# A change to a kernel

A Trainium2 kernel in raw Bass. Each change is traced through the code before it is run; then its result is given, and at the end why.

## The inputs

From the reference program:

~~~python
D_MODEL = 1024
BATCH = 1
SEQ = 1024
DEPTH = 1
CHUNK = 64
Q_BLOCK = 128
FOX_HEAD_DIM = 64
FOX_WIDTH = D_MODEL // 2
FOX_HEADS = FOX_WIDTH // FOX_HEAD_DIM
MLSTM_HEAD_DIM = 128
MLSTM_WIDTH = D_MODEL - FOX_WIDTH
MLSTM_HEADS = MLSTM_WIDTH // MLSTM_HEAD_DIM
MIX_WIDTH = FOX_WIDTH + MLSTM_WIDTH
CONV_WIDTH = 4
D_FF = 2816
N_MOD = 9
EPS = 1e-6
IN_SIZES = (FOX_WIDTH, FOX_WIDTH, FOX_WIDTH, FOX_HEADS,
            MLSTM_WIDTH, MLSTM_WIDTH, MLSTM_WIDTH, MLSTM_WIDTH, MLSTM_HEADS, MLSTM_HEADS)
IN_COLS = sum(IN_SIZES)
kernel_name = 'hymba_fox_mlstm_macaron_adaln'
_drawn_inputs = setup_inputs
def setup_inputs(seed: int = 0) -> dict:
    key = jax.random.key(seed)
    ks = jax.random.split(key, 20)
    f32 = jnp.float32
    def dense(k, shape, fan_in):
        return jax.random.normal(k, shape, f32) * fan_in ** -0.5
    def small(k, shape, s=0.02):
        return jax.random.normal(k, shape, f32) * s
    L = DEPTH
    return {
        'x': jax.random.normal(ks[0], (BATCH, SEQ, D_MODEL), f32),
        'c': jax.random.normal(ks[1], (BATCH, D_MODEL), f32),
        'w_ada': dense(ks[2], (L, D_MODEL, N_MOD * D_MODEL), D_MODEL),
        'b_ada': small(ks[3], (L, N_MOD * D_MODEL)),
        'w_ffn1_in': dense(ks[4], (L, D_MODEL, 2 * D_FF), D_MODEL),
        'w_ffn1_out': dense(ks[5], (L, D_FF, D_MODEL), D_FF),
        'w_mix_in': dense(ks[6], (L, D_MODEL, IN_COLS), D_MODEL),
        'b_fox_f': jnp.linspace(1.0, 5.0, FOX_HEADS, dtype=f32)[None] + small(ks[7], (L, FOX_HEADS), 0.1),
        'b_m_i': small(ks[8], (L, MLSTM_HEADS), 0.1),
        'b_m_f': jnp.linspace(3.0, 6.0, MLSTM_HEADS, dtype=f32)[None] + small(ks[9], (L, MLSTM_HEADS), 0.1),
        'w_conv': dense(ks[10], (L, CONV_WIDTH, 2 * MLSTM_WIDTH), CONV_WIDTH),
        'b_conv': small(ks[11], (L, 2 * MLSTM_WIDTH)),
        'g_mhn': 1.0 + small(ks[12], (L, MLSTM_WIDTH)),
        'w_mix_out': dense(ks[13], (L, MIX_WIDTH, D_MODEL), MIX_WIDTH),
        'w_ffn2_in': dense(ks[14], (L, D_MODEL, 2 * D_FF), D_MODEL),
        'w_ffn2_out': dense(ks[15], (L, D_FF, D_MODEL), D_FF),
        'g_final': 1.0 + small(ks[16], (D_MODEL,)),
    }
def setup_inputs(seed=0):
    import zlib
    import numpy as np
    out = dict(_drawn_inputs(seed))
    spreads = {}
    factors = {'b_m_i': 64.0, 'b_conv': 8.0, 'g_mhn': 24.86, 'g_final': 2.836}
    for name, (base, spread) in spreads.items():
        noise = np.random.default_rng([zlib.crc32(name.encode()), seed]).standard_normal(out[name].shape)
        drawn = base * np.exp(spread * noise) if base else spread * noise
        out[name] = jnp.asarray(drawn.astype(out[name].dtype))
    for name, factor in factors.items():
        out[name] = (out[name] * factor).astype(out[name].dtype)
    return out
~~~

## The kernel

This version passes the check below. Parts that the changes do not touch are left out, as marked.

~~~python
from contextlib import ExitStack
import concourse.bass as bass
from concourse import mybir
F32 = mybir.dt.float32
F32R = mybir.dt.float32r
BF16 = mybir.dt.bfloat16
ALU = mybir.AluOpType
ACT = mybir.ActivationFunctionType
AX = mybir.AxisListType
P = 128
BANK = 512
EPS = 1e-6
NEG = -1e30
class Core:
    X, H_HI, H_LO = 0, 32, 64
# ... lines 16 to 25 left out
    def __init__(self, nc, ctx, x):
# ... lines 27 to 31 left out
        self.ident = self.sb("ident", [P, P])
# ... lines 33 to 38 left out
        self.bank = ctx.enter_context(nc.psum_tensor("bank", [P, 8, BANK], F32))
# ... lines 40 to 55 left out
class Norm:
    def __init__(self, core, tag, shift, scale1, junk, xn, first_bank, places=None, dve_tiles=(5, 7),
# ... lines 58 to 72 left out
        self.lo_done = s(f"{tag}_lo_done")
# ... lines 74 to 110 left out
    def turn(self, pe, t):
# ... lines 112 to 114 left out
        if t >= 2:
            pe.wait_ge(self.lo_done, 2 * (t - 2) + 2)
        for half in range(2):
            for k in range(4):
                mm = pe.transpose(c.bank[:, self.bank_of(t) + half, k * P:(k + 1) * P],
                                  self.xn[t][:, (4 * half + k) * P:(4 * half + k + 1) * P], c.ident[:, :])
# ... lines 121 to 129 left out
    def keep_lo(self, dve, t):
        for half in range(2):
            dve.wait_ge(self.hi_done, 2 * t + half + 1)
            dve.tensor_tensor(self._h(self.c.h_lo, t, half), self._turned(t, half),
                              self._h(self.c.h_hi, t, half).bitcast(F32),
                              ALU.subtract).then_inc(self.lo_done, 1)
# ... lines 136 to 146 left out
    def halve_dve(self, dve, t, hv, stored):
        for half in range(2):
            turned = self._turned(t, half)
            dve.wait_ge(self.hi_done, 4 * t + 2 * half + 2 if t < 4 else 2 * t + half + 9)
            if t < 4 or half:
                dve.tensor_tensor(self._h(self.c.h_lo, t, half), turned, self._h(self.c.h_hi, t, half).bitcast(F32),
                                  ALU.subtract).then_inc(self.lo_done, 1)
# ... lines 154 to 165 left out
    def turn_halved(self, pe, t, hv):
# ... lines 167 to 169 left out
        for half in range(2):
            if 2 <= t < 6:
                pe.wait_ge(self.lo_done, 2 * (t - 2) + half + 1)
            elif t >= 6:
                pe.wait_ge(hv.made[("t1", "t3")[half]], t - 5)
            for k in range(4):
                mm = pe.transpose(c.bank[:, self.bank_of(t) + half, k * P:(k + 1) * P],
                                  self.xn[t][:, (4 * half + k) * P:(4 * half + k + 1) * P], c.ident[:, :])
            mm.then_inc(self.turned, 1)
class HalvedInput:
    OF = {"p1": "b11", "p2": "b21", "p3": "b22", "p6": "t2", "p7": "t3", "p5": "t1", "p4": "t4"}
# ... lines 181 to 190 left out
    def start(self, tag, by_tile):
        s = self.c.sem
        cut = ("t1", "t2", "t3", "t4") if by_tile else self.OPS + ("b12",)
# ... lines 194 to 196 left out
        self.lo_done = {op: s(f"{tag}_{op}_lo_done") for op in cut}
# ... lines 198 to 218 left out
        h = self.c.h_lo
        return {"b11": h[:, k, 0:BANK], "b21": h[:, 4 + k, 0:BANK], "t3": h[:, k, BANK:2 * BANK],
                "b22": h[:, 4 + k, BANK:2 * BANK], "t1": self.t1_lo[:, k, :], "t2": self.t2_lo[:, k, :],
                "t4": self.t4_lo[:, k, :]}[op]
    def cut_hi(self, act, op, ready=None):
        for k in range(4):
            if op in self.made:
                self.wait_made(act, op, k)
            if ready is not None:
                act.wait_ge(ready, k + 1)
            act.copy(self.hi(op, k), self.source(op, k)).then_inc(self.hi_done[op], 1)
    def cut_lo(self, eng, op, after=None, ks=range(4)):
        for k in ks:
            eng.wait_ge(self.hi_done[op], k + 1)
            if after is not None:
                self.wait_made(eng, after, k)
            eng.tensor_tensor(self.lo(op, k), self.source(op, k), self.hi(op, k).bitcast(F32),
                              ALU.subtract).then_inc(self.lo_done[op], 1)
    def cut_plain_lo(self, dve, op, k):
        dve.wait_ge(self.hi_done[op], k + 1)
        dve.tensor_tensor(self.plain_lo(op, k), self.source(op, k), self.hi(op, k).bitcast(F32), ALU.subtract)\
            .then_inc(self.plain_lo_done[op], 1)
    def make_t1(self, dve, ready=None, ks=range(4)):
        for k in ks:
            if ready is not None:
                dve.wait_ge(ready, k + 1)
            dve.wait_ge(self.lo_done["b11"], k + 1)
            dve.tensor_tensor(self.source("t1", k), self.source("b12", k), self.source("b11", k),
                              ALU.subtract).then_inc(self.made["t1"], 1)
    def make_t2(self, dve, ready=None, ks=range(4)):
        for k in ks:
            if ready is not None:
                dve.wait_ge(ready, k + 1)
            dve.wait_ge(self.made["t1"], k + 1)
            dve.tensor_tensor(self.source("t2", k), self.source("b22", k), self.source("t1", k),
                              ALU.subtract).then_inc(self.made["t2"], 1)
    def make_t3(self, pool, ready=None):
        for k in range(4):
            if ready is not None:
                pool.wait_ge(ready, k + 1)
            pool.wait_ge(self.made["t1"], k + 1)
            pool.tensor_tensor(self.source("t3", k), self.source("b22", k), self.source("b12", k),
                               ALU.subtract).then_inc(self.made["t3"], 1)
    def make_t4(self, dve):
        for k in range(4):
            self.wait_made(dve, "t2", k)
            if not self.by_tile:
                dve.wait_ge(self.lo_done["b21"], k + 1)
            dve.tensor_tensor(self.source("t4", k), self.source("b21", k), self.source("t2", k),
                              ALU.subtract).then_inc(self.made["t4"], 1)
class InWeights:
# ... lines 270 to 275 stand in the diff
        self.skip = 1 if plain else 0
        if plain:
            self.extra = [core.at(f"{tag}_in_extra{i}", [P, BANK], core.G + 4 + 2 * i, F32R) for i in range(2)]
        self.steps = w_in.shape[2] // (4 * P)
        self.src = w_in.rearrange("a (k p) (g f b n) -> (a p) k g f b n", p=P, g=2, f=2, n=P)
        self.loaded = [core.kept_sem(f"{tag}_in_loaded{j}") for j in range(2)]
# ... lines 282 to 287 stand in the diff
    def after(self, b, p, g):
        return self.before(b) + 2 * self.order(b).index(p) + g + 1
    def load(self, sp, b):
        for g in range(2):
            for f in range(2):
                sp.dma_start(self.buf.raw_in[b % 2][:, g, f, :, :], self.src[:, :, g, f, b, :])\
                    .then_inc(self.loaded[b % 2], 16)
    def block(self, b, g, f, k):
        return self.buf.raw_in[b % 2][:, g, f, 4 * k:4 * k + 4, :].rearrange("p k n -> p (k n)")
    def source(self, b, m):
        if self.plain and b == 0:
            return self.block(0, m % 2, m // 2 % 2, m // 4)
        g, p = m % 2, self.order(b)[m // 2]
        return {"p1": self.block(b, g, 0, 0), "p2": self.block(b, g, 0, 1), "p6": self.block(b, g, 0, 0),
                "p7": self.block(b, g, 1, 0), "p5": self.buf.s1[:, g, :], "p3": self.block(b, g, 0, 1),
                "p4": self.block(b, g, 1, 1)}[p]
    def hi(self, q):
        i = q % self.R
        if self.plain and q == 7:
            return self.extra[0][:, :]
        return self.buf.ring_a_hi[:, i, :] if i < 3 else self.buf.ring_b[:, i - 3, 0, :]
    def lo(self, q):
        i = q % self.R
        if self.plain and q == 7:
            return self.extra[1][:, :]
        return self.buf.ring_a_lo[:, i, :] if i < 3 else self.buf.ring_b[:, i - 3, 1, :]
# ... lines 314 to 320 stand in the diff
        pool.wait_ge(self.summed, 8 * (b - self.skip) + 1 + g)
        pool.tensor_tensor(self.block(b, g, 1, 0), self.block(b, g, 0, 0), self.block(b, g, 1, 0),
                           ALU.subtract).then_inc(self.summed, 1)
    def sum13(self, pool, b):
        for g in range(2):
            self.sum1(pool, b, g)
        for g in range(2):
            self.sum3(pool, b, g)
    def sum2(self, pool, b):
        for g in range(2):
            pool.wait_ge(self.lo_done, self.before(b) + 1 + g)
            pool.wait_ge(self.summed, 8 * (b - self.skip) + 3 + g)
            pool.tensor_tensor(self.block(b, g, 0, 0), self.buf.s1[:, g, :], self.block(b, g, 0, 0),
# ... lines 334 to 340 stand in the diff
    def cut_hi(self, act, b, m, freed=None):
        q, p = self.before(b) + m, self.order(b)[m // 2]
        if m < 2:
            act.wait_ge(self.loaded[b % 2], 64 * (b // 2) + 64)
        if p in self.SUM and b >= self.skip:
            act.wait_ge(self.summed, 8 * (b - self.skip) + self.SUM[p] + m % 2)
        if q >= self.R and b >= self.skip:
            act.wait_ge(freed, q - self.R + 1)
        act.copy(self.hi(q), self.source(b, m)).then_inc(self.hi_done, 1)
    def cut_lo(self, pool, b, m):
        q = self.before(b) + m
        pool.wait_ge(self.hi_done, q + 1)
        pool.tensor_tensor(self.lo(q), self.source(b, m), self.hi(q).bitcast(F32), ALU.subtract)\
            .then_inc(self.lo_done, 1)
class FfnBuffers:
    def __init__(self, core, w_ada):
        c, KD, D = core, core.KD, core.D
        M = w_ada.shape[2] // D
        self.raw_in = [c.at(f"ffn_raw_in{j}", [P, 2, 2, KD, P], c.W_RAW[j]) for j in range(2)]
        self.ring_a_hi = c.at("ffn_ring_a_hi", [P, 3, BANK], c.RING_A, F32R)
        self.ring_a_lo = c.at("ffn_ring_a_lo", [P, 3, BANK], c.RING_A + 6, F32R)
        self.ring_b = c.at("ffn_ring_b", [P, 4, 2, BANK], c.RING_B, F32R)
        self.s1 = c.at("ffn_s1", [P, 2, BANK], c.S_TEMP)
        self.g = c.at("ffn_g", [P, 4, BANK], c.G)
        self.u = c.at("ffn_u", [P, 4, BANK], c.U)
        self.ada_ring = c.at("ada_ring", [P, 4, 2 * D], c.ADA_RING)
        self.ada_more = c.at("ada_more", [P, 2, 2 * D], c.G)
        self.lead_acc = c.at("ada_lead_acc", [P, 2 * D], c.LEAD_ACC)
        self.start_junk = c.at("start_junk", [P, D], c.START_JUNK)
        self.start_xn = c.at("start_xn", [P, 2, D], c.START_XN)
        self.rest = c.at("ada_rest", [P, 3, Start.COLS], c.ADA)
        at = [c.SMALL]
        def small(name, shape):
            kb = at[0]
            at[0] += -(-shape[1] * 4 // 32) * 32 / 1024
            return c.at(name, shape, kb)
        self.c_act = small("c_act", [P, KD])
        self.brow = small("b_ada_rows", [(M + 1) * KD, P])
        self.bcol = small("b_ada_cols", [P, M * KD])
        self.mcol = small("mod_cols", [P, M * KD])
        self.mrow = small("mod_row_tiles", [(M - 2) * KD, P])
        self.ones = small("ada_ones", [P, 1])
        self.t_low = c.at("ffn_t_low", [P, 3, BANK], c.T_LOW)
        self.t_high = c.at("ffn_t_high", [P, 8, BANK], c.T_HIGH)
        self.a_stage = c.at("ffn_a_stage", [P, 12, BANK], c.A_STAGE)
        self.w_stage = c.at("ffn_w_stage", [P, 12, BANK], c.W_STAGE)
        op = lambda n, j, i: c.at(f"ffn_{n}{j}", [P, 2, BANK], c.OPS[j] + 4 * i, F32R)
        self.a_hi, self.a_lo = [op("a_hi", j, 0) for j in range(2)], [op("a_lo", j, 1) for j in range(2)]
        self.w_hi, self.w_lo = [op("w_hi", j, 2) for j in range(2)], [op("w_lo", j, 3) for j in range(2)]
        self.tmp = c.at("ffn_tmp", [P, 2, BANK], c.TMP)
# ... lines 391 to 398 left out
class Start:
# ... lines 400 to 432 left out
    def wait_summed(self, eng, k):
        if k in self.BY_PE:
            eng.wait_ge(self.summed_by_pe, self.BY_PE.index(k) + 1)
        else:
            eng.wait_ge(self.summed, self.BY_DVE.index(k) + 1)
# ... lines 438 to 470 left out
    def pool_part(self, pool):
        c = self.c
        pool.memset(c.ident[:, :], 0.0).then_inc(self.consts, 1)
        pool.wait_ge(self.consts, 1)
        pool.affine_select(out=c.ident[:, :], in_=c.ident[:, :], compare_op=ALU.not_equal,
# ... lines 476 to 522 left out
    def turn(self, pe, t):
# ... lines 524 to 528 left out
        for half in range(2):
            for k in range(4):
                mm = pe.transpose(c.bank[:, 4 + 2 * (t % 2) + half, k * P:(k + 1) * P],
                                  self.xn[t % 2][:, (4 * half + k) * P:(4 * half + k + 1) * P], c.ident[:, :])
            mm.then_inc(self.turned, 1)
    def pe_lead(self, pe):
# ... lines 535 to 537 left out
        pe.transpose(c.bank[:, 0, 0:(self.M + 1) * KD], self.brow[:, :],
                     c.ident[0:(self.M + 1) * KD, 0:(self.M + 1) * KD]).then_inc(self.b_turned, 1)
# ... lines 540 to 643 left out
    def pe_finish(self, pe):
        pe.wait_ge(self.rest_final, 4)
        pe.transpose(self.c.bank[0:(self.M - 2) * self.c.KD, 7, 0:P], self.mcol[:, 2 * self.c.KD:], self.c.ident[:, :])\
# ... lines 647 to 650 left out
class PlainStep:
    def __init__(self, core, halved, weights, start, part):
        self.c, self.hv, self.weights, self.start, self.part = core, halved, weights, start, part
# ... lines 654 to 699 left out
        for bank, i in ((4, U2), (6, U3)):
# ... lines 701 to 747 left out
    def tensor(self, pe, p_ready):
        c, hv, w, st = self.c, self.hv, self.weights, self.start
        for half in range(2):
            for k in range(8):
                op = self.op(k, half)
                if half == 0:
# ... lines 754 to 756 left out
                    if k % 4 == 0:
                        pe.wait_ge(w.lo_done, k + 4)
                    pe.wait_ge(hv.lo_done[op], k % 4 + 1)
# ... lines 760 to 781 left out
class FfnOut:
    ORDER = ("p1", "p5", "p6", "p3", "p7", "p2", "p4")
    X = ("p1", "p6", "p7", "p4")
    FRESH = ("p1", "p5", "p2")
    A = ("a11", "s1", "s2", "s4", "s3", "a12", "a22")
    W = {"p1": "w11", "p5": "w12", "p6": "w22", "p3": "w22", "p7": "w11", "p2": "w21", "p4": "w21"}
    SUMS = ("p5", "p6", "p7", "p4")
    TARGET = {"p1": (0, 0), "p5": (1, 1), "p6": (0, 1), "p3": (0, 1), "p7": (1, 1), "p2": (0, 0), "p4": (1, 0)}
# ... lines 790 to 793 left out
    def __init__(self, core, tag, buf, w_out, spill):
# ... lines 795 to 800 left out
        self.hi_done, self.lo_done = s("out_hi_done"), s("out_lo_done")
# ... lines 802 to 806 left out
    def n_of(self, p, j):
        return self.ORDER.index(p) * self.J + j
    def load_a(self, sp, n):
        if n >= self.STAGES:
            sp.wait_ge(self.lo_done, 2 * (n - self.STAGES) + 1)
        sp.dma_start(self.buf.a_stage[:, n % self.STAGES, :], self.spill[n, :, :])\
            .then_inc(self.a_loaded[n % self.STAGES], 16)
    def load_w(self, sp, n):
        p, j = self.items[n]
        if n >= self.STAGES:
            sp.wait_ge(self.lo_done, 2 * (n - self.STAGES) + 2)
        f, d = int(self.W[p][1]) - 1, int(self.W[p][2]) - 1
        dst = self.buf.t_row(j) if p == "p1" else self.buf.w_stage[:, n % self.STAGES, :]
# ... lines 820 to 825 left out
    def w_source(self, n):
        p, j = self.items[n]
        return self.buf.t_row(j) if p in ("p1", "p5", "p6", "p4") else self.buf.w_stage[:, n % self.STAGES, :]
# ... lines 829 to 837 left out
    def sum_w(self, dve, n):
# ... lines 839 to 843 left out
        before = self.ORDER[self.ORDER.index(p) - 1] if p != "p7" else "p6"
        dve.wait_ge(self.lo_done, 2 * self.n_of(before if p != "p4" else "p7", j) + 2)
        if p == "p7":
# ... lines 847 to 849 left out
    def cut_hi(self, act, n):
# ... lines 851 to 855 left out
        if p in self.SUMS:
            act.wait_ge(self.w_summed, self.SUMS.index(p) * self.J + j + 1)
# ... lines 858 to 860 left out
    def cut_lo(self, dve, n):
        for i, (hi, lo, source) in enumerate(((self.buf.a_hi, self.buf.a_lo, self.a_source(n)),
                                              (self.buf.w_hi, self.buf.w_lo, self.w_source(n)))):
            dve.wait_ge(self.hi_done, 2 * n + 1 + i)
            dve.tensor_tensor(self.op(lo, n), source, self.op(hi, n).bitcast(F32), ALU.subtract)\
                .then_inc(self.lo_done, 1)
    def multiply(self, pe, n):
        p, j = self.items[n]
        at = self.ORDER.index(p)
        pe.wait_ge(self.lo_done, 2 * n + 2)
        for i in range(4):
            bank = (4 if p in self.X else 0) + i
            if j == 0 and p not in ("p1", "p5"):
                before = max(k for k in range(at) if (self.ORDER[k] in self.X) == (p in self.X))
                pe.wait_ge(self.evicted, 4 * before + i + 1)
# ... lines 876 to 886 left out
    def evict(self, dve, p, i):
        at, d = self.ORDER.index(p), self.TARGET[p][1]
# ... lines 889 to 896 left out
    def add(self, dve, p, i):
        at, (h, d) = self.ORDER.index(p), self.TARGET[p]
# ... lines 899 to 903 left out
    def final(self, t):
        return 4 * self.ORDER.index("p2" if t < 4 else "p4") + t % 4 + 1
def ffn(core, tag, buf, halved, weights, w_out, spill, x_dram, gate_row, next_mod=None, g_final=None, out=None,
        start_in=None, after=None, lead=None):
# ... lines 908 to 927 left out
    BANK_OF = {"p1": 0, "p2": 0, "p6": 2, "p7": 2, "p5": 4, "p3": 4, "p4": 2}
    part = lambda which, i: (buf.g, buf.u)[which][:, i, :]
    def p3_early(b):
        return b == 0 and not weights.plain and weights.first == InWeights.FIRST
    def bank_of(b, p):
        return 6 if p3_early(b) and p == "p5" else BANK_OF[p]
    place = {"a11": part(1, C11), "a22": part(1, U3), "a12": part(1, C11), "s1": part(0, U2), "s2": part(0, C11),
             "s3": part(1, U2), "s4": part(0, U3)}
    plain = PlainStep(core, halved, weights, start, part) if start else None
    place_of = lambda b, a: part(1, S1) if b < FIRST and a == "a12" else place[a]
    with nc.Block() as block:
        @block.sync
        def _(sp):
            def store(b, *operands):
                for a in operands:
                    sp.wait_ge(made[a], b + 1)
                    sp.dma_start(spill[fo_operands.index(a) * STEPS + b, :, :], place_of(b, a)).then_inc(spilled[a], 16)
# ... lines 945 to 952 left out
            for b in range(STEPS):
# ... lines 954 to 963 left out
                if b + 2 < STEPS:
                    sp.wait_ge(weights.lo_done, weights.before(b + 1))
                    weights.load(sp, b + 2)
                if rest:
                    start.load_rest(sp, b, 6)
                if start and b == start.STEPS + 1:
                    start.store_rows(sp)
                if b == LAST:
                    sp.wait_ge(weights.lo_done, weights.before(STEPS))
                    for n in range(fo.EARLY):
                        fo.load_a(sp, n)
                        if n < 3:
                            fo.load_w(sp, n)
                store(b, "a22")
                if rest:
                    start.load_rest(sp, b, 7)
                store(b, "s1", "s2", "s3")
                if b >= FIRST:
                    store(b, "a12")
                store(b, "s4")
            for a in fo_operands:
                sp.wait_ge(spilled[a], 16 * STEPS)
            sp.wait_ge(p_ready, weights.before(STEPS))
            for n in range(len(fo.items)):
                if n >= fo.EARLY:
                    fo.load_a(sp, n)
                if n >= 3:
                    fo.load_w(sp, n)
                if n == 4:
                    sp.dma_start(buf.gate[:, :], core.mod(gate_row)).then_inc(fo.gate_loaded, 16)
                if n in fo.X_AT:
                    t = fo.X_AT.index(n)
                    if lead and t == 0:
                        lead.wait_stored(sp)
                    sp.dma_start(core.xres[:, t, :], x_dram[t * P:(t + 1) * P, :])\
                        .then_inc(fo.x_loaded[t // 4], 16)
                if n == 44:
                    if next_mod is not None:
                        norm.load(sp, next_mod)
                    else:
                        sp.dma_start(buf.scale1[:, :], g_final.partition_broadcast(P)).then_inc(norm.loaded, 16)
            if next_mod is not None:
                sp.wait_ge(fo.lo_done, 2 * (len(fo.items) // fo.STAGES * fo.STAGES))
                after.load(sp)
            else:
                for t in range(NS):
                    sp.wait_ge(norm.scaled, t + 1)
                    sp.dma_start(out[0, t * P:(t + 1) * P, :], core.xres[:, t, :]).then_inc(stored, 16)
                sp.wait_ge(stored, 16 * NS)
        @block.gpsimd
        def _(pool):
            def weight_parts(b):
# ... lines 1016 to 1022 stand in the diff
                        halved.cut_lo(pool, "t3")
                    if b == FIRST and start and m == 7:
                        halved.cut_lo(pool, "b22", after="t2")
            if start:
                start.pool_part(pool)
                weights.sum13(pool, 1)
                halved.make_t3(pool, start.h_b22)
                weight_parts(1)
            else:
                lead.gpsimd(pool)
                for m in range(4, 8):
                    weights.cut_lo(pool, 0, m)
                halved.cut_lo(pool, "t3")
                for m in range(8, N):
                    weights.cut_lo(pool, 0, m)
            for b in range(FIRST + 1, STEPS):
                weights.sum13(pool, b)
                weight_parts(b)
            if next_mod is None:
                for t in range(NS):
                    norm.inverse(pool, t)
            else:
                for t in range(4):
                    norm.inverse(pool, t)
                for t in range(4, NS):
                    norm.inverse(pool, t)
        @block.scalar
        def _(act):
            def keep_s1(b, g):
                act.wait_ge(p_ready, weights.after(b, "p1", g))
                if b and g == 0:
                    act.wait_ge(made["a12"], b)
                elif b > FIRST:
                    act.wait_ge(c21_made, 2 * (b - FIRST))
                elif b:
                    act.wait_ge(spilled["a12"], 16)
                    act.wait_ge(made["s4"], 1)
                act.copy(part(g, S1), core.bank[:, g, :]).then_inc(s1_kept, 1)
            def silu11(b):
                act.wait_ge(p_ready, weights.after(b, "p2", 0))
                if b:
                    act.wait_ge(spilled["s2"], 16 * b)
                    act.wait_ge(made["s4"], b)
                act.activation(part(0, C11), core.bank[:, 0, :], ACT.Silu).then_inc(g11_done, 1)
            def silu(b, i, made):
                act.wait_ge(made, 2 * (b - FIRST) + 1)
                act.activation(part(0, i), part(0, i), ACT.Silu).then_inc(silu_done, 1)
            def next_op(b, m):
                if m < N - weights.R:
                    weights.cut_hi(act, b, m + weights.R, p_ready)
                elif b < LAST:
                    weights.cut_hi(act, b + 1, m + weights.R - N, p_ready)
            if start:
                start.act_lead(act)
                plain.scalar(act, p_ready, g11_done, lambda i: part(0, i), (C11, S1, U2, U3))
            else:
                lead.scalar(act, lambda g: keep_s1(0, g))
                halved.cut_hi(act, "t2")
            for b in range(FIRST, STEPS):
# ... lines 1082 to 1090 stand in the diff
                    if m == 13:
                        silu(b, S1, c21_made)
                    next_op(b, m)
                    if b == FIRST and m in (1, 3, 5):
                        halved.cut_hi(act, {1: "t3", 3: "t1", 5: "t4"}[m])
                    if b == LAST and m in (11, 13):
                        fo.cut_hi(act, (m - 11) // 2)
            for n in range(2, len(fo.items)):
                fo.cut_hi(act, n)
                if 70 <= n < 74:
                    act.wait_ge(fo.added, fo.final(n - 70))
                    norm.square(act, n - 70)
            if next_mod is not None:
                act.wait_ge(fo.lo_done, 2 * len(fo.items) - 1)
                after.cut_hi(act)
            for t in range(NS):
                if next_mod is not None:
                    norm.keep_hi(act, t)
                if t < 4:
                    act.wait_ge(fo.added, fo.final(t + 4))
                    norm.square(act, t + 4)
        @block.vector
        def _(dve):
            def hidden11(b):
                dve.wait_ge(p_ready, weights.after(b, "p2", 1))
                dve.wait_ge(g11_done, b + 1)
                if b:
                    dve.wait_ge(spilled["a12" if b > FIRST else "a11"], 16 * b)
                dve.tensor_tensor(part(1, C11), core.bank[:, 1, :], part(0, C11), ALU.mult).then_inc(made["a11"], 1)
            def sum_onto(b, p, g, src, dst, made):
                dve.wait_ge(p_ready, weights.after(b, p, g))
                dve.tensor_tensor(dst, core.bank[:, bank_of(b, p) + g, :], src, ALU.add).then_inc(made, 1)
            def make_u2(b, g):
                dve.wait_ge(s1_kept, 2 * (b - FIRST) + 1 + g)
                if b:
                    dve.wait_ge(spilled[("s1", "s3")[g]], 16 * b)
                    dve.wait_ge(made["s2"], b)
                sum_onto(b, "p6", g, part(g, S1), part(g, U2), u2_made)
            def make_u3(b, g):
                if b:
                    dve.wait_ge(spilled[("s4", "a22")[g]], 16 * b)
                sum_onto(b, "p7", g, part(g, S1), part(g, U3), u3_made)
            def make_c22(b, g):
                dve.wait_ge(u3_made, 2 * (b - FIRST) + 1 + g)
                sum_onto(b, "p5", g, part(g, U3), part(g, U3), c22_made)
            def make_c12(b, g):
                dve.wait_ge(u2_made, 2 * (b - FIRST) + 1 + g)
                if p3_early(b):
                    sum_onto(b, "p5", g, part(g, U2), part(g, U2), p5_added)
                    dve.wait_ge(p5_added, g + 1)
                sum_onto(b, "p3", g, part(g, U2), part(g, U2), c12_made)
            def make_c21(b, g):
# ... lines 1143 to 1145 left out
                sum_onto(b, "p4", g, part(g, S1), part(g, (S1, C11)[g]), c21_made)
# ... lines 1147 to 1150 left out
            def sums123(b):
                for op, in0, in1, how, after in (("s1", part(1, U2), part(1, U3), ALU.add, (a21_made, made["a22"])),
                                                 ("s2", place["s1"], part(1, C11), ALU.subtract, (made["s1"],)),
                                                 ("s3", part(1, C11), part(1, U2), ALU.subtract, (made["s2"],))):
                    for sem in after:
# ... lines 1156 to 1160 left out
            if start:
                start.dve_lead(dve, weights)
                plain.vector(dve)
                halved.make_t4(dve)
                plain.hidden(dve, 1, C11, part(1, C11), g11_done, 1, plain.ready, 2, made["a11"])
                plain.hidden(dve, 3, S1, part(1, S1), plain.silu_done, 1, plain.ready, 4, made["a12"])
                halved.cut_lo(dve, "t2", after="t4")
                plain.hidden(dve, 5, U2, part(1, U2), plain.silu_done, 2, p_ready, 6, a21_made)
                plain.hidden(dve, 7, U3, part(1, U3), plain.silu_done, 3, p_ready, 8, made["a22"])
                sums123(0)
                sum4(0)
            else:
                lead.vector(dve)
                halved.make_t4(dve)
                halved.cut_lo(dve, "t2", after="t4")
            for b in range(FIRST, STEPS):
# ... lines 1177 to 1187 left out
                if b == FIRST:
                    halved.cut_lo(dve, "t1", after="t2", ks=(0, 1))
                make_u2(b, 1)
                if b == FIRST:
                    halved.cut_lo(dve, "t1", after="t2", ks=(2, 3))
# ... lines 1193 to 1230 left out
            for n in range(1, len(fo.items)):
# ... lines 1232 to 1234 left out
                if at >= 1 and j in fo.EVICT_AT[at == 6]:
                    fo.evict(dve, fo.ORDER[at - 1], fo.EVICT_AT[at == 6].index(j))
                if at >= 1 and j - 1 in fo.EVICT_AT[at == 6]:
                    fo.add(dve, fo.ORDER[at - 1], fo.EVICT_AT[at == 6].index(j - 1))
# ... lines 1239 to 1243 left out
            if next_mod is not None:
                norm.scale(dve, 3)
                dve.wait_ge(fo.lo_done, 2 * len(fo.items))
                after.cut_lo(dve)
            else:
                scale_out(3)
            for t in range(NS + 2):
                if t < 4:
                    fo.evict(dve, "p4", t)
                if 1 <= t < 5:
                    fo.add(dve, "p4", t - 1)
# ... lines 1255 to 1263 left out
        def _(pe):
            def product(b, m):
                q, g, p, e = weights.before(b) + m, m % 2, weights.order(b)[m // 2], b - FIRST
                op, fresh = HalvedInput.OF[p], p in ("p1", "p6", "p5") or (p3_early(b) and p == "p3")
                dst = core.bank[:, bank_of(b, p) + g, :]
                pe.wait_ge(weights.lo_done, q + 1)
                if p == "p1" and b:
                    pe.wait_ge((g11_done, made["a11"])[g], b)
                if p == "p2":
                    pe.wait_ge(s1_kept, 2 * e + 1 + g)
                if p == "p6" and e:
                    pe.wait_ge(c21_made, 2 * e - 1 + g)
                elif p == "p6" and b:
                    pe.wait_ge((plain.silu_done, made["a12"])[g], 1)
                if p == "p7":
                    pe.wait_ge(u2_made, 2 * e + 1 + g)
                if p == "p5" and e:
                    pe.wait_ge(c12_made, 2 * e - 1 + g)
                elif p == "p5" and b:
                    pe.wait_ge((plain.silu_done, a21_made)[g], (2, 1)[g])
                if p == "p3" and not p3_early(b):
                    pe.wait_ge(c22_made, 2 * e + 1 + g)
                if p == "p4":
                    pe.wait_ge(u3_made, 2 * e + 1 + g)
                if lead and b == 0:
                    lead.before(pe, p, g)
                for k in range(4):
                    if e == 0 and g == 0 and op in halved.lo_done:
                        pe.wait_ge(halved.lo_done[op], k + 1)
# ... lines 1293 to 1298 left out
            if start:
                start.pe_lead(pe)
                plain.tensor(pe, p_ready)
# ... lines 1302 to 1316 left out
            if next_mod is not None:
                for t in range(NS):
                    norm.turn(pe, t)
                    if 2 <= t < 6:
                        pe.wait_ge(norm.lo_done, 2 * (t - 2) + 2)
                        pe.wait_ge(fo.evicted, 4 * len(fo.ORDER) - 4 + t - 1)
                        after.first_values(pe, t - 2)
# ... lines 1324 to 1339 left out
class MixerStart:
    EARLY = 4
    def __init__(self, core, w_mix_in, b_fox_f, b_m_i, b_m_f, w_conv, b_conv, g_mhn):
        KD = core.KD
        FH, MH, TAPS = b_fox_f.shape[1], b_m_i.shape[1], w_conv.shape[1]
        NG = FH + 2 * MH
        self.core, self.biases, self.w_conv, self.b_conv, self.g_mhn = (core, (b_fox_f, b_m_i, b_m_f), w_conv,
                                                                        b_conv, g_mhn)
# ... lines 1348 to 1386 left out
        with self.core.nc.allow_non_contiguous_dma(reason="16 gate columns"):
# ... lines 1388 to 1419 left out
def mixer(core, ms, w_mix_in, b_fox_f, b_m_i, b_m_f, w_conv, b_conv, g_mhn, w_mix_out,
          gate_row, x_spill):
    nc, KD, D, S, NS = core.nc, core.KD, core.D, core.S, core.NS
    FH, MH = b_fox_f.shape[1], b_m_i.shape[1]
# ... lines 1424 to 1467 left out
    pv_ready, y_done = s("pv_ready"), s("y_done")
# ... lines 1469 to 1502 left out
    before = esb("before", [P, NS, FH])
# ... lines 1504 to 1512 left out
    rinv = core.at("mx_rinv", [P, 4, P], 120)
# ... lines 1514 to 1562 left out
    def token_product(pe, k, t, bank=None):
# ... lines 1564 to 1567 left out
    def by_token(pe, c, ready, before, done_already=lambda k, t: False, bank_of=lambda t: None):
        for k in range(KD):
# ... lines 1570 to 1572 left out
            for t in range(NS):
                if done_already(k, t):
                    continue
                before(k, t)
# ... lines 1577 to 1607 left out
    with nc.Block() as block:
# ... lines 1609 to 1665 left out
        def _(pool):
# ... lines 1667 to 1677 left out
            pool.tensor_copy(ident_b[:, :], core.ident[:, :]).then_inc(pool_set, 1)
# ... lines 1679 to 1731 left out
        def _(act):
# ... lines 1733 to 1749 left out
            def keep_qk(p, g):
                half = slice((g % 2) * BANK, (g % 2 + 1) * BANK)
                act.wait_ge(fq_ready, p * 4 + (QK_ORDER.index(g) + 1))
# ... lines 1753 to 1764 left out
            def keep_pt(p, n, first):
                w = min((BLOCK[n] + 1) * P, BANK)
                act.wait_ge(pt_ready, p * PER + (n + 1))
                if not (first and n < 4):
                    act.wait_ge(pv_ready, p * NS + (n // 2 - 1))
                act.copy(pt_of(n, 0, w), turned_bank(n, 0)[:, 0:w]).then_inc(pt_act, 1)
            def keep_rinv(p, q, first):
                act.wait_ge(pv_ready, p * NS + (q + 1))
                if not (first and q < 2):
                    act.wait_ge(y_done, p * NS + (q - 1))
                act.copy(rinv[:, 2 + q % 2, :], core.bank[:, 6 + q % 2, P:2 * P]).then_inc(rinv_kept, 1)
# ... lines 1776 to 1877 left out
        def _(dve):
# ... lines 1879 to 1902 left out
            link(dve.memset(before[:, 0, :], 0.0))
            for t in range(1, NS):
                link(dve.tensor_tensor(before[:, t, :], before[:, t - 1, :], total[:, t - 1, 0:FH], ALU.add))
            link(dve.tensor_tensor(rows_in[:, 0:FH, :], gates(cum_in, 0, FH), gates(before, 0, FH), ALU.add))
# ... lines 1907 to 1913 left out
            def cut_qk(p, g):
                half = slice((g % 2) * BANK, (g % 2 + 1) * BANK)
                hi, lo = ((fq_hi, fq_lo), (fk_hi, fk_lo))[g // 2]
                dve.wait_ge(fq_kept, p * 4 + (QK_ORDER.index(g) + 1))
# ... lines 1918 to 1934 left out
            def keep_pt(p, n, first):
# ... lines 1936 to 1939 left out
                if not (first and n < 4):
                    dve.wait_ge(pv_ready, p * NS + (n // 2 - 1))
                dve.tensor_copy(pt_of(n, BANK, w), core.bank[:, 5, 0:w - BANK]).then_inc(pt_dve, 1)
            def invert(p, q, first):
                dve.wait_ge(prob_done, p * PER + (2 * q + 2))
                if not (first and q < 2):
                    dve.wait_ge(pv_ready, p * NS + (q - 1))
                dve.reciprocal(rinv[:, q % 2, :].rearrange("p (e d) -> p e d", e=2),
                               rowsum[:, 2 * q:2 * q + 2].unsqueeze(2).to_broadcast([P, 2, HD]))\
                    .then_inc(rinv_made, 1)
            def normalise(p, q):
                dve.wait_ge(rinv_kept, p * NS + (q + 1))
                i = BLOCK[2 * q]
                dve.tensor_tensor(yT_fox[:, bass.ds(p, 1), i * P:(i + 1) * P].rearrange("p a s -> p (a s)"),
                                  core.bank[:, 6 + q % 2, 0:P], rinv[:, 2 + q % 2, :], ALU.mult).then_inc(y_done, 1)
# ... lines 1955 to 2079 left out
        def _(pe):
            pe.wait_ge(small_loaded, 16 * 8)
            pe.transpose(core.bank[:, 0, 0:NCONST], const_rows[:, :], core.ident[0:NCONST, 0:NCONST])\
# ... lines 2083 to 2092 left out
            for t in range(NS):
                if t % 4 == 0:
                    pe.wait_ge(zrow_kept, t // 4 + 1)
                mm = pe.transpose(core.bank[:, 1, t * 2 * NG:(t + 1) * 2 * NG], zrows[0:2 * NG, t * P:(t + 1) * P],
                                  core.ident[0:2 * NG, 0:2 * NG])
# ... lines 2098 to 2127 left out
            pe.transpose(core.bank[0:NR * NS, 6, 0:P], rows_in[:, :, :].rearrange("p r t -> p (r t)"),
                         core.ident[:, :]).then_inc(rows_turned, 1)
            project_qk(0, 2)
            def scores(p, q, first):
                i = BLOCK[2 * q]
                w, rows = (i + 1) * P, slice(i * P, (i + 1) * P)
                heads = [slice(e * HD, (e + 1) * HD) for e in range(2)]
                if q == 0:
                    pe.wait_ge(fq_cut, p * 4 + 3)
                    if first:
                        pe.wait_ge(rows_kept, 1)
                if BLOCK[2 * q] == NS // 2 - 1:
                    pe.wait_ge(fq_cut, p * 4 + 4)
                if not (first and q == 0):
                    pe.wait_ge(logit_done, p * PER + 2 * q)
                for b in range((w + BANK - 1) // BANK):
                    k0, k1 = b * BANK, min((b + 1) * BANK, w)
                    k2 = max(k1, k0 + 2 * P)
                    for m, (left, right) in enumerate(((fq_hi, fk_hi), (fq_hi, fk_lo), (fq_lo, fk_hi))):
                        for e in range(2):
                            pe.matmul(core.bank[:, 2 * e + b, 0:k2 - k0], left[heads[e], rows], right[heads[e], k0:k2],
                                      start=(m == 0), stop=(m == 2 and k1 < w))
                for e in range(2):
                    pe.matmul(core.bank[:, 2 * e + b, k1 - k0 - P:k1 - k0], ident_b[:, :], mask_f[:, :],
                              start=False, stop=True).then_inc(score_ready, 1)
            def turn_prob(p, n, first):
                i = BLOCK[n]
                pe.wait_ge(prob_done, p * PER + (n + 1))
                if n >= 1:
                    pe.wait_ge(pt_act, p * PER + (n if n <= SHORT else n - 1))
                    if n <= SHORT + 1:
                        pe.wait_ge(pt_dve, p * LONG[-1] + LONG[n - 1])
                elif not first:
                    pe.wait_ge(pt_act, p * PER)
                for j in range(i + 1):
                    mm = pe.transpose(turned_bank(n, j // 4)[:, (j % 4) * P:(j % 4 + 1) * P],
                                      prob[:, n % RP, j * P:(j + 1) * P], core.ident[:, :])
                mm.then_inc(pt_ready, 1)
            def values(p, q, first):
                i, bank = BLOCK[2 * q], core.bank[:, 6 + q % 2, :]
                pe.wait_ge(pt_act, p * PER + (2 * q + 2))
                if LONG[2 * q + 1] > (LONG[2 * q - 1] if q else 0):
                    pe.wait_ge(pt_dve, p * LONG[-1] + LONG[2 * q + 1])
                if not (first and q < 2):
                    pe.wait_ge(y_done, p * NS + (q - 1))
                if q == 1:
                    pe.wait_ge(fq_cut, p * 4 + 4)
                for j in range(i + 1):
                    for e in range(2):
                        pe.matmul(bank[e * HD:(e + 1) * HD, 0:P], v_fox[:, j, bass.ds(p * (2 * HD) + e * HD, HD)],
                                  pt_of(2 * q + e, j * P, (j + 1) * P), start=(j == 0), stop=(j == i))
# ... lines 2179 to 2186 stand in the diff
                    scores(p, q, first)
                    if q in (6, 7):
                        values(p, q - 2, first)
                        turn_rinv(p, q - 2)
                        turn_prob(p, 2 * q - 2, first)
                    else:
                        turn_prob(p, 2 * q - 2, first)
                        if q == 1:
                            project_q0(p, first, range(KD - 2, KD))
                        else:
                            values(p, q - 2, first)
                            turn_rinv(p, q - 2)
                    turn_prob(p, 2 * q - 1, first)
                    if q in STEP_OF and not last:
                        if STEP_OF[q] % 2:
                            pe.wait_ge(logit_done, p * PER + NS)
                        project_qk(p + 1, STEP_OF[q])
                turn_prob(p, PER - 2, first)
                turn_prob(p, PER - 1, first)
                values(p, NS - 2, first)
                values(p, NS - 1, first)
                turn_rinv(p, NS - 2)
                turn_rinv(p, NS - 1)
                if not last:
                    scores(p + 1, 0, False)
            scores(0, 0, True)
            for p in range(PAIRS):
                fox_body(p, p == 0, p == PAIRS - 1)
            def mv_waits(k, t):
                if k == 0 and t in (0, 4):
                    if t == 0:
                        pe.wait_ge(logit_done, PAIRS * PER)
                    else:
                        pe.wait_ge(y_done, PAIRS * NS)
            by_token(pe, C_MV, v_ready, mv_waits)
            def project(h, g):
                slot, c = head_w(3 * h + g // 2)
                if g % 2 == 0:
                    pe.wait_ge(w_lo_done[slot], c + 1)
                if g >= 4:
                    pe.wait_ge(x_kept, h * X_PER + (g - 3))
                elif h > 0:
                    pe.wait_ge(x_kept, h * X_PER - (g == 0))
                by_feature(pe, core.bank[:, g % 4, :], slot, g % 2).then_inc(x_ready, 1)
            pe.wait_ge(v_kept_even, NS)
            pe.wait_ge(v_kept_odd, NS)
            for g in range(4):
                project(0, g)
            def turn_out(done):
                for j in range(NS):
                    if j % 4 == 0:
                        pe.wait_ge(yb_done, done + (j // 4 + 1))
                    mm = pe.transpose(core.bank[:, (7, 4)[j // 4], j % 4 * P:(j % 4 + 1) * P], o_all[:, j, 0:P],
                                      core.ident[:, :])
# ... lines 2241 to 2255 left out
            def ml_body(h, first, last):
# ... lines 2257 to 2274 left out
                for j in range(NS):
                    mm = pe.transpose(core.bank[:, 4 + j // 4, c_of(j % 4)], mkT[:, c_of(j)], core.ident[:, :])
# ... lines 2277 to 2296 left out
                for j in range(NS):
                    mm = pe.transpose(core.bank[:, (7, 4)[j // 4], c_of(j % 4)], dec[:, c_of(j)],
                                      core.ident[:, :])
# ... lines 2300 to 2331 left out
class OutProjection:
    def __init__(self, core, ms, halved, weights, kept, w_mix_out, x_spill, next_mod):
        self.c, self.ms, self.hv, self.weights, self.x_spill, self.next_mod = core, ms, halved, weights, x_spill, next_mod
# ... lines 2335 to 2377 left out
        ms, norm, weights, NS = self.ms, self.norm, self.weights, self.c.NS
# ... lines 2379 to 2490 left out
    def before(self, pe, p, g):
        NS, norm, made = self.c.NS, self.norm, self.hv.made
        if p == "p1" and g == 0:
            pe.wait_ge(norm.lo_done, 8)
            pe.wait_ge(self.added, 2 * NS - 2)
        if p == "p3" and g == 0:
            pe.wait_ge(norm.lo_done, 12)
            pe.wait_ge(made["t3"], NS - 5)
        if p == "p5" and g == 0:
            pe.wait_ge(made["t3"], NS - 4)
# ... lines 2501 to 2506 left out
def program(nc, x, c, w_ada, b_ada, w_ffn1_in, w_ffn1_out, w_mix_in, b_fox_f, b_m_i, b_m_f,
            w_conv, b_conv, g_mhn, w_mix_out, w_ffn2_in, w_ffn2_out, g_final, out):
    with ExitStack() as ctx:
        core = Core(nc, ctx, x)
# ... lines 2511 to 2514 left out
        ffn1_weights = InWeights(core, "f1", buf, w_ffn1_in, InWeights.LATER, plain=True)
        ffn2_weights = InWeights(core, "f2", buf, w_ffn2_in, InWeights.FIRST)
        ms = MixerStart(core, w_mix_in, b_fox_f, b_m_i, b_m_f, w_conv, b_conv, g_mhn)
        ffn(core, "f1", buf, halved, ffn1_weights, w_ffn1_out, hidden, x[0], 2, next_mod=3,
            start_in=(x, c, w_ada, b_ada), after=ms)
# ... lines 2520 to 2542 left out
~~~

## The check

Each version is built for the chip and then run in the instruction-level simulator with its race detector on. The run must end, and the outputs must be finite and agree with the reference within bounds. A version can fail by a data race, a semaphore race, a deadlock, NaN or inf, wrong values, a read of memory that it has not written, or a refusal by the build. The simulator fills memory that was never written with NaN and refuses most reads of bytes that still belong to an earlier tile. The race detector takes semaphore waits and drains, with what follows from them, as order. Queue order serves between TensorE's matmuls and transposes, except in the row-tile case below; on another engine it does not order a compute instruction's write after an earlier compute instruction's read, whatever the distance. It also counts as data races, when nothing orders them, two engines on one PSUM bank and 32-partition quadrant, reads included; two matmuls from different row tiles of one tiling mode into one bank and quadrant; and two Pool instructions in which different Q7 cores both read or both write the same 16 partitions, the cores being counted from each operand's start partition. A wait on an engine's compute instruction covers its earlier compute instructions. Most reads of SBUF or PSUM bytes last written under another tensor's name are refused, padding included.

## Change 1, to the kernel above

~~~diff
--- before.py
+++ after.py
@@ -270,6 +270,7 @@
     N, R = 14, 7
     FIRST = ("p1", "p2", "p3", "p6", "p7", "p5", "p4")
     LATER = ("p1", "p2", "p6", "p7", "p5", "p3", "p4")
+    SECOND = ("p1", "p5", "p2", "p6", "p7", "p3", "p4")
     SUM = {"p5": 1, "p7": 3, "p6": 5, "p3": 7}
     def __init__(self, core, tag, buf, w_in, first, plain=False):
         self.c, self.buf, self.first, self.plain = core, buf, first, plain
@@ -282,6 +283,8 @@
         self.summed = core.kept_sem(f"{tag}_in_summed")
         self.hi_done, self.lo_done = core.kept_sem(f"{tag}_in_hi_done"), core.kept_sem(f"{tag}_in_lo_done")
     def order(self, b):
+        if b == 1 and not self.plain:
+            return self.SECOND
         return self.LATER if b else self.first
     def before(self, b):
         return 0 if b == 0 else self.N * (b - self.skip) + 8 * self.skip
@@ -314,7 +317,7 @@
     def sum1(self, pool, b, g):
         pool.wait_ge(self.loaded[b % 2], 64 * (b // 2) + 64)
         if b > self.skip:
-            pool.wait_ge(self.lo_done, self.after(b - 1, "p5", 1))
+            pool.wait_ge(self.lo_done, max(self.after(b - 1, op, 1) for op in ("p5", "p6")))
         pool.tensor_tensor(self.buf.s1[:, g, :], self.block(b, g, 1, 0), self.block(b, g, 1, 1), ALU.add)\
             .then_inc(self.summed, 1)
     def sum3(self, pool, b, g):
@@ -334,7 +337,7 @@
                                ALU.subtract).then_inc(self.summed, 1)
     def sum4(self, pool, b):
         for g in range(2):
-            pool.wait_ge(self.lo_done, self.before(b) + 3 + g)
+            pool.wait_ge(self.lo_done, self.after(b, "p2", g))
             pool.wait_ge(self.summed, 8 * (b - self.skip) + 5 + g)
             pool.tensor_tensor(self.block(b, g, 0, 1), self.block(b, g, 0, 1), self.block(b, g, 0, 0),
                                ALU.subtract).then_inc(self.summed, 1)
@@ -1016,7 +1019,7 @@
                 for m in range(N):
                     if m == 2:
                         weights.sum2(pool, b)
-                    if m == 4:
+                    if m == 2 * weights.order(b).index("p2") + 2:
                         weights.sum4(pool, b)
                     weights.cut_lo(pool, b, m)
                     if b == FIRST and start and m == 5:
@@ -1082,9 +1085,9 @@
                 for m in range(N):
                     if m < 2 and (b or start):
                         keep_s1(b, m)
-                    if m == 2:
+                    if m == 2 * weights.order(b).index("p2"):
                         silu11(b)
-                    if weights.order(b)[m // 2] == "p5" and m % 2:
+                    if m == 2 * max(weights.order(b).index(op) for op in ("p5", "p7")) + 1:
                         silu(b, U3, c22_made)
                     if m == 11:
                         silu(b, U2, c12_made)
@@ -2179,8 +2182,7 @@
             def turn_rinv(p, q):
                 bank = core.bank[:, 6 + q % 2, :]
                 pe.wait_ge(rinv_made, p * NS + (q + 1))
-                pe.matmul(bank[:, P:2 * P], rinv[:, q % 2, :], core.ident[:, :], start=True, stop=True)\
-                    .then_inc(pv_ready, 1)
+                pe.transpose(bank[:, P:2 * P], rinv[:, q % 2, :], core.ident[:, :]).then_inc(pv_ready, 1)
             def fox_body(p, first, last):
                 project_q0(p, first, range(0, KD - 2))
                 for q in range(1, NS):
~~~

### Trace

1. The hunks in order.
 - `SECOND` is a new class tuple; `order(b)` returns it for b == 1 of the non-plain weights (f2). This alters `source`, `after`, `cut_hi` and `product` for block 1.
 - `sum1` waits for the later of p5 and p6 of the previous block (semaphore `lo_done`, buffer `s1`).
 - `sum4` waits for `after(b, "p2", g)` instead of a constant.
 - The Pool loop issues `sum4` at m = 2·index(p2)+2.
 - The Act loop issues `silu11` at 2·index(p2), and the U3 silu at 2·max(index p5, index p7)+1.
 - `turn_rinv` becomes a transpose into banks 6/7, columns P:2P.

2. Which blocks really change? With `plain=True`, skip is 1 and the order stays LATER.
 - LATER: p2 is index 1, so `silu11` is at m=2 and `sum4` at m=4. p5 is index 4 and p7 index 3, giving 9 as before.
 - FIRST (f2 block 0): p2 is index 1, and `after(0,"p2",g)` = 3+g as before. p5 is index 5, giving 11 as before.
 - `sum1` after a LATER block: p5 gives 10 and p6 gives 6. After FIRST: p5 gives 12 and p6 gives 8. Both keep the old value.
 - Only block 1 of f2 differs: m 0,1 p1; 2,3 p5; 4,5 p2; 6,7 p6; 8,9 p7; 10,11 p3; 12,13 p4. It has seven distinct names, each once, and `before(1)` = 14.

3. Are the raw weight buffers overwritten too early in block 1?
 - `sum13(1)` takes `summed` to 9..12, `sum2` to 13, 14 and `sum4` to 15, 16.
 - `sum2` at m=2 waits `lo_done` ≥ 15+g, which is p1's cut, then overwrites block(0,0).
 - `sum3`'s read of that block is covered by `summed` ≥ 8+3+g.
 - `sum4` runs at m=6 and waits `after(1,"p2",g)` = 14+4+g+1 = 19+g. Those are the p2 cuts at m=4,5, already issued on Pool.
 - The old constant, 17+g, would have named p5's cuts, so the edited line is needed and correct. Each cut_lo waits for its `hi_done`, so Act's read of block(0,1) is covered too.

4. `s1` in block 1: p5 is cut at m=2,3, while `sum2(1)` also reads `s1`. Can `sum1(2)` overwrite it before `sum2(1)` has read it?
 - The wait is max(14+4, 14+8) = 22, which is p6's g=1 cut.
 - That cut waits `hi_done` ≥ 22. Act's copy there waits `summed` ≥ 8+5+1 = 14, which is `sum2(1)` with g=1.
 - The read therefore precedes the write by semaphores, not by Pool queue order, and the p5 reads are covered as well.

5. Can the prefetch deadlock? Act at (0, m≥7) cuts block 1's m−7.
 - `cut_hi(1,2)`, issued at next_op(0,9), waits `summed` ≥ 9 from `sum1(1)`. Pool reaches `sum1(1)` after cut_lo(0,13), whose hi copy Act issued at next_op(0,6). No cycle.
 - `cut_hi(1,6)` (p6) at next_op(0,13) needs `sum2(1)`, which needs only cuts 0 and 1.
 - `cut_hi(1,8)` (p7) needs `sum3`.
 - `cut_hi(1,10)` (p3) at next_op(1,3) needs `sum4(1)`, and so cuts 4 and 5. Their hi copies are issued at next_op(0,11) and (0,12).
 - Slot reuse waits `p_ready` ≥ q−7+1, which does not depend on the names of the parts.

6. PSUM: p5 of block 1 now goes into banks 4/5 before p2. Who last read them?
 - In block 0, p3 is early, so banks 4/5 hold p3 and p5 lies in 6/7. `make_c12(0,g)` reads 4+g.
 - PE waits `c12_made` ≥ 2·1−1+g = 1+g. That is exactly the last reader of bank 4+g.
 - Inside block 1, p5 is in `fresh`. Bank 4 then stays until p3, which waits `c22_made` ≥ 3+g, so DVE has read the p5-only value before p3 accumulates. `make_c12` then adds p5+p3, as in LATER.
 - p2 still accumulates on p1 in banks 0/1 after `s1_kept`; p5 lies in other banks between them. p6 waits `c21_made` and p7 waits `u2_made`, as before.

7. Does the earlier wait for `c12_made` make a cycle? It would if DVE issued `make_c12(0,·)` after something needing block 1's p2, such as `hidden11(1)`. The DVE loop body (1193 to 1230) is left out.
 - Printed lines constrain it. p2 of block 1 already needs `s1_kept` from `keep_s1(1,0)`, which follows Act's `silu(0,U2,c12_made)` and waits `made["a12"]` ≥ 1. So c12(0,0) already had to precede p2 of block 1.
 - For g=1: c21's g=1 target is part(1,C11), which also holds a11. `sums123` forms s3 from part(1,C11) and part(1,U2) behind s1, which waits `a21_made`. U2's second half is c12(0,1), so c12(0,1) comes before a12 and before keep_s1(1,0). No new cycle appears.

8. Act in block 1: `silu11(1)` at m=4 waits `p_ready` ≥ after(1,"p2",0) = 19. The next_op at m=4 waits the same product count, 18−... corrected: q = 14+11 = 25, so it waits 25−7+1 = 19. They agree.
 - At m=2,3 Act waits only for the p5 products, which need nothing later from Act. p2 needs `s1_kept` ≥ 3+g, given at m=0,1.
 - At m=9 the U3 silu waits `c22_made` ≥ 3, which needs u3 (p7 g=0, product m=8) and p5. The operands for m=8,9 were cut before then.
 - p3 waits `c22_made`, which does not depend on this silu. Leaving it at index p5 (m=3) would have stalled; the max closes that. The silu order U3, U2, S1 is preserved.

9. SP: load(b+2) waits `lo_done` ≥ before(b+1), i.e. every cut of the block, p3's included. That covers `sum4`'s read of block(0,0). At b=1 this needs cut_hi(1,13), issued at Act m=6, behind `silu11(1)`. Its waits, `spilled["s2"]` ≥ 16 and `made["s4"]` ≥ 1, are block 0 events, and SP's b=0 trip stores them. `hidden11(1)` likewise needs only block 0 spills.

10. `turn_rinv`: `matmul(out, rinv, ident)` gave rinv.T.
 - `transpose(out, rinv, ident)` gives in.T as well. `rinv` has the default dtype like `ident`, and the bank is F32. `turn_prob` transposes through the same F32 identity.
 - The Trainium skill's PSUM page warns that only 1- and 2-byte transposes write paired slots; this one is 4-byte.
 - Bits: `start=True` already cleared the bank's bits, and `values(p,q)` is complete before `turn_rinv(p,q)` is issued. The next group in that bank begins with `start` true, so nothing depends on the bits left behind. Columns 0:P keep their data.
 - `.then_inc(pv_ready, 1)` stays one per q, behind the values on the same PE, so `keep_rinv` and the `pv_ready` waits keep their counts. `invert` fills all 2×HD = 128 columns before `rinv_made`.

11. Weighing: no fault was found. The riskiest new access is `sum1(2)` overwriting `s1` after `sum2(1)` has read it, closed by the max over p5 and p6. Next is the early p5 write to bank 4, closed by `c12_made` ≥ 2e−1+g. What remains uncertain is the unprinted DVE loop. The forecast is that the version passes.

Verdict before the run: it passes the check (chance of passing: 88 in 100).

### Result

The version passed the check.

## Why change 1 passed

A near version deadlocked:

~~~text
DeadlockException: Deadlock detected!
simulate(): machine quiescent with 35 timeline(s) still parked — deadlock:
  core 0 I-156: parked on SemWait { wait: SyncWait { sync_type: semaphore, id: 151, ant_name: Some("f1_a11_made"), wait_mode: sem_ge_imm, wait_value: Some(2), wait_reg: None }, receive_overhead_ns: 0 }
  core 0 I-1570: parked on SemWait { wait: SyncWait { sync_type: semaphore, id: 142, ant_name: Some("f1_p_ready"), wait_mode: sem_ge_imm, wait_value: Some(11), wait_reg: None }, receive_overhead_ns: 8 }
[cut]
~~~

From that version to this one:

~~~diff
--- before.py
+++ after.py
@@ -270,5 +270,6 @@
     N, R = 14, 7
     FIRST = ("p1", "p2", "p3", "p6", "p7", "p5", "p4")
-    LATER = ("p1", "p5", "p2", "p6", "p7", "p3", "p4")
+    LATER = ("p1", "p2", "p6", "p7", "p5", "p3", "p4")
+    SECOND = ("p1", "p5", "p2", "p6", "p7", "p3", "p4")
     SUM = {"p5": 1, "p7": 3, "p6": 5, "p3": 7}
     def __init__(self, core, tag, buf, w_in, first, plain=False):
@@ -283,4 +284,6 @@
         self.hi_done, self.lo_done = core.kept_sem(f"{tag}_in_hi_done"), core.kept_sem(f"{tag}_in_lo_done")
     def order(self, b):
+        if b == 1 and not self.plain:
+            return self.SECOND
         return self.LATER if b else self.first
     def before(self, b):
@@ -1083,7 +1086,7 @@
                     if m < 2 and (b or start):
                         keep_s1(b, m)
-                    if weights.order(b)[m // 2] == "p2" and m % 2 == 0:
+                    if m == 2 * weights.order(b).index("p2"):
                         silu11(b)
-                    if m == (11 if p3_early(b) else 10):
+                    if m == 2 * max(weights.order(b).index(op) for op in ("p5", "p7")) + 1:
                         silu(b, U3, c22_made)
                     if m == 11:
~~~

The change could most easily have broken at the first halved block, where `t1` is still being cut. p5 multiplies `t1`, and `product` waits on `halved.lo_done[op]` when `e == 0 and g == 0`. Act issues that high cut only at m = 3 of `b == FIRST`.

The near version put p5 second for every block after 0, so also for f1, whose first such block is 1. There `before(1)` = 8, so p5 with g = 0 is q = 10 and raises `p_ready` to 11. Act at m = 2 runs `next_op`: q = 8+2+7 = 17, waiting `p_ready` ≥ 11. That product waits for `t1`'s low cut, which waits for the high cut at m = 3, behind Act's wait. The cycle is closed. The message's `f1_p_ready` ≥ 11 fits it. I-1570 is likely Act's instruction; `f1_a11_made` ≥ 2 is likely SP's store, downstream.

`if b == 1 and not self.plain:` prevents this: f1 keeps LATER, where 11 is p2's product and p5 comes at m = 8. In f2, block 0 is FIRST and cuts `t1`; block 1 has e = 1, so its p5 makes no `t1` wait. The code decides this: an engine parked on a wait issues nothing later in its program.

On a chip. No chip run of this version is shown, and a pass in the simulator leaves that open.

The trace in hindsight. The forecast was right. Step 2 decided it by confining the new order to f2's block 1, but no step followed `t1`'s cuts, the reason that matters.

Step 8 is false in "Act waits only for the p5 products": `next_op(1,2)` also waits `summed` ≥ 12 and `next_op(1,3)` waits ≥ 15. Step 10 is false in "values(p,q) is complete before turn_rinv(p,q) is issued": no printed wait says so; only TensorE program order serves.

Step 7's a12 ordering and step 8's "would have stalled" rest on left-out DVE lines. The result settles step 7's doubt about a cycle for this version; the m = 3 placement was not run.

To carry over. When a product is moved earlier in a block, check in the first block that uses its operand whether that operand's cuts are issued behind a wait for the moved product. An order selected per block must be checked for every weight set that selects it.
